# A change to a kernel

A Trainium2 kernel in Tile. Each change is traced through the code before it is run; then its result is given, and at the end why.

## The inputs

From the reference program:

~~~python
D_MODEL = 1024
BATCH = 1
SEQ = 256
DEPTH = 2
DN_HEAD_DIM = 128
DN_HEADS = D_MODEL // (2 * DN_HEAD_DIM)
DN_WIDTH = DN_HEADS * DN_HEAD_DIM
DN_CONV = 5
DN_CHUNK = 64
HG_EXPAND = 128
HG_HEAD_DIM = 128
HG_HEADS = D_MODEL // (2 * HG_HEAD_DIM)
HG_KEY_WIDTH = HG_HEADS * HG_EXPAND
HG_VAL_WIDTH = HG_HEADS * HG_HEAD_DIM
HG_CHUNK = 32
D_FF = 2816
FFN_CONV = 3
EPS = 1e-6
IN_SIZES = (3 * DN_WIDTH, DN_WIDTH, 2 * DN_HEADS, 2 * DN_HEADS,
            HG_KEY_WIDTH, HG_KEY_WIDTH, HG_KEY_WIDTH, HG_VAL_WIDTH, HG_VAL_WIDTH,
            D_MODEL, D_MODEL)
IN_COLS = 4 * DN_WIDTH + 4 * DN_HEADS + 3 * HG_KEY_WIDTH + 2 * HG_VAL_WIDTH + 2 * D_MODEL
HEAD_DIM = 64
N_HEADS = D_MODEL // HEAD_DIM
A_KV_HEADS = 4
CMP_BLOCK = 32
CMP_STRIDE = 16
CMP_HIDDEN = 256
SEL_BLOCK = 64
N_SELECT = 16
WINDOW_A = 512
QUERY_BLOCK = 128
B_KV_HEADS = 2
WINDOW_B = 128
N_A_LAYERS = max(1, DEPTH // 2)
CONV_WIDTH = 3
ROPE_THETA = 10000.0
NEG = -1e30
FORCE = 1e6
def setup_inputs(seed=0):
    out = dict(first_inputs(seed))
    for name, value in second_inputs(seed + 1).items():
        if name != "x":
            out[name + "_2"] = value
    return out
def setup_inputs(seed=0):
    import zlib
    import numpy as np
    out = dict(_drawn_inputs(seed))
    spreads = {}
    factors = {'dn_norm': 4.406,
     'hg_norm': 4.816,
     'ffn_conv_bias': 3.147,
     'norm_attn_2': 6.011,
     'norm_ffn_2': 2.77,
     'kv_norm_2': 8.0,
     'b_sinks_2': 9.368,
     'ffn_conv_b_2': 2.82,
     'final_norm_2': 8.061}
    for name, (base, spread) in spreads.items():
        noise = np.random.default_rng([zlib.crc32(name.encode()), seed]).standard_normal(out[name].shape)
        drawn = base * np.exp(spread * noise) if base else spread * noise
        out[name] = jnp.asarray(drawn.astype(out[name].dtype))
    for name, factor in factors.items():
        out[name] = (out[name] * factor).astype(out[name].dtype)
    return out
~~~

## The kernel

This version passes the check below. Parts that the changes do not touch are left out, as marked.

~~~python
from contextlib import ExitStack, contextmanager
import numpy as np
import concourse.bass as bass
import concourse.tile as tile
from concourse import mybir
from concourse._compat import with_exitstack
F32 = mybir.dt.float32
F32R = mybir.dt.float32r
AF = mybir.ActivationFunctionType
ALU = mybir.AluOpType
AX = mybir.AxisListType
PSUM = bass.MemoryType.PSUM
P = 128
S = 256
D = 1024
KD = D // P
FF = 2816
KF = FF // P
EPS = 1e-6
DEPTH = 2
HD = 4
# ... lines 22 to 28 stand in the diff
OFF = 64
def _const_parts():
    i = np.arange(P)
    parts = {}
    parts["ident"] = np.eye(P, dtype=np.float32)
    parts["ones"] = np.ones((P, P), np.float32)
    parts["eps"] = np.full((P, 1), EPS, np.float32)
    parts["lnqs"] = np.full((P, 1), -0.5 * np.log(128.0), np.float32)
    r, c = i[:, None], i[None, :]
    parts["um"] = r <= c
    parts["lm"] = r >= c
    parts["us"] = r < c
    parts["ls"] = r > c
    parts["nm0"] = np.where(r <= c, 0.0, NEG)
    parts["nm1"] = np.where(r <= c, 0.0, -NEG)
    t = np.arange(32)[None, :]
    for L in (16, 8, 4, 2, 1):
        parts[f"h{L}"] = ((r % 32) // (2 * L) == t // (2 * L)) & ((r % 32) // L != t // L)
    parts["h0"] = (r % 32) == t
    parts["cau"] = np.where(c <= r, 0.0, NEG)
    parts["band"] = np.where(c > r, 0.0, NEG)
    parts["bandcau"] = np.concatenate([parts.pop("band"), parts["cau"]], axis=1)
    parts["zcau"] = np.concatenate([np.zeros((P, P)), parts["cau"]], axis=1)
    half = 32
    inv = (np.float32(10000.0) ** (-np.arange(half, dtype=np.float32) / np.float32(half))).astype(np.float32)
    for n, pos in (("", np.arange(S)), ("c", np.arange(NB) * 16 + 31)):
        ang = (pos.astype(np.float32)[None, :] * inv[:, None]).astype(np.float32)
        cs, sn = np.cos(ang).astype(np.float32), np.sin(ang).astype(np.float32)
        parts["cos" + n] = np.concatenate([cs] * 4, axis=0)
        parts["sin" + n] = np.concatenate([-sn, sn, -sn, sn], axis=0)
    cv, cn = [], []
    for q in range(2):
        ok = (np.arange(16) * 16 + 31)[None, :] <= (i + q * P)[:, None]
        ok = ok & (np.arange(16) < NB)[None, :]
# ... lines 63 to 73 stand in the diff
        cols, arrays = 0, []
        for n, a in parts.items():
            h = 2 if n in LATE else 0 if a.shape[1] <= 8 or n in FIRST else 1
            if h != g:
                continue
            off[n] = (g, cols, a.shape[1])
            cols += a.shape[1]
            arrays.append(np.ascontiguousarray(a, dtype=np.float32))
        groups.append(np.concatenate(arrays, axis=1))
    return off, groups
def _chan(a):
    return a.reshape(a.shape[0] // P, P).T
def _blocks(w, cb=128):
    k, c = w.shape
    return np.ascontiguousarray(w.reshape(k // P, P, c // cb, cb).transpose(2, 1, 0, 3))
class K:
    def __init__(self, tc, ctx, offs, ins):
        self.tc, self.nc, self.ctx, self.offs, self.ins = tc, tc.nc, ctx, offs, ins
        nc = self.nc
        self.table, self.group, self.split = None, [], []
        e = ctx.enter_context
        self.cp = e(tc.tile_pool(name="cp", bufs=1))
        self.xp = e(tc.tile_pool(name="xp", bufs=1))
        self.sp = e(tc.tile_pool(name="sp", bufs=2))
        self.wp = e(tc.tile_pool(name="wp", bufs=1))
        self.dp = e(tc.tile_pool(name="dp", bufs=1, space=bass.MemoryType.DRAM))
        self.psd = e(tc.tile_pool(name="psd", bufs=2, space=PSUM))
        self.psn = e(tc.tile_pool(name="psn", bufs=1, space=PSUM))
        self.cst = {}
        self.consts(0, self.cp, nc.scalar)
        self.x = self.xp.tile([P, KD, S], F32, name="x")
        self.sum_on, self.fetched, self.ready, self.ahead = nc.gpsimd, [], [], 0
        self.warm()
        for k0, k1 in ((0, 2), (2, 4), (4, 8)):
            nc.sync.dma_start(self.x[:, k0:k1], ins["x"][:, k0:k1])
            if k0 == 0:
                self.fetched.append(self.fetch(ins["win"][0][0], KD, P))
        self.norm_tiles()
        self.fill(self.xp)
    def norm_tiles(self):
        self.xh = self.xp.tile([P, KD, S], F32R, name="xh", tag="xh", bufs=1)
        self.xl = self.xp.tile([P, KD, S], F32R, name="xl", tag="xl", bufs=1)
    def fill(self, pool):
        t = pool.tile([P, OFF // 4], F32, name="fill")
        self.nc.gpsimd.memset(t[:, :1], 0.0)
    def warm(self):
        nc = self.nc
        z = self.cp.tile([P, P], F32, name="wz")
        nc.vector.memset(z, 0.0)
        ps = self.psn.tile([P, 512], F32, name="pn", tag="pn")
        for i in range(14):
            nc.tensor.matmul(ps[:, :P], z, z, start=True, stop=True)
    def fetch(self, src, kc, cols):
# ... lines 127 to 141 left out
    def c(self, name):
        g, o, w = self.offs[name]
        return self.cst[g][:, o : o + w]
    def weight(self, src, kc, cols):
# ... lines 146 to 150 left out
        with self.tc.high_priority(self.ahead):
            self.split = [nc.scalar.copy(hi[:, :n], raw[:, :n])]
            nc.vector.tensor_sub(lo[:, :n], raw[:, :n], hi[:, :n].bitcast(F32))
        return hi[:, :n].rearrange("p (k c) -> p k c", c=cols), lo[:, :n].rearrange("p (k c) -> p k c", c=cols)
    def mm3(self, out, whi, wlo, xs, kc, c0, k0=0, first=True, last=True, n=P):
        nc = self.nc
        xh, xl = xs
        for k in range(kc):
            a, b = whi[:, k, c0 : c0 + n], wlo[:, k, c0 : c0 + n]
            nc.tensor.matmul(out, a, xh[:, k0 + k, :], start=first and k == 0, stop=False)
            nc.tensor.matmul(out, a, xl[:, k0 + k, :], start=False, stop=False)
            nc.tensor.matmul(out, b, xh[:, k0 + k, :], start=False, stop=last and k == kc - 1)
# ... lines 163 to 190 left out
    def rsqrt(self, ms):
        nc = self.nc
        n = ms.shape[-1]
        r, y, t = [self.sp.tile([P, 4], F32, name=v, tag=v)[:, :n] for v in ("rcol", "rs", "rt")]
# ... lines 195 to 202 left out
    def norm_end(self, bc=True):
        nc = self.nc
        ps = self.psn.tile([P, 512], F32, name="pn", tag="pn")
        for s, sqs in self.acc.items():
            for j in range(2):
                o = 2 * s + j
                for i, sq in enumerate(sqs):
# ... lines 210 to 212 left out
        nc.vector.tensor_scalar(ms[:, :2], ps[:, :2], 1.0 / D, EPS, ALU.mult, ALU.add)
        if n > 2:
            nc.vector.tensor_scalar(ms[:, 2:], ps[:, 2:4], 1.0 / D, None, ALU.mult)
# ... lines 216 to 218 left out
        if bc:
            self.rbc = self.sp.tile([P, S], F32, name="rbc", tag="rbc")
            nc.scalar.copy(self.rbc, self.rows(self.rcol, ps[:, S:]))
    def rows(self, col, pb):
        nc = self.nc
        dg = self.sp.tile([P, 2, P], F32, name="dg", tag="sq", bufs=3)
        for j in range(2):
            nc.vector.tensor_scalar_mul(dg[:, j, :], self.c("ident"), col[:, j : j + 1])
# ... lines 227 to 240 left out
        self.tc.add_manual_dep(ins.ins, after.ins.name, info, reason="table order")
    def rbc2(self):
        return self.rbc.rearrange("p (o t) -> p o t", o=1).to_broadcast([P, 2, S])
# ... lines 244 to 254 left out
    def proj_down(self, wsrc, act, kc, nxt, fin=None):
        self.norm_begin(nxt is not None)
        parts = [(k, min(8, kc - k)) for k in range(0, kc, 8)]
# ... lines 258 to 260 left out
        for j, c in seq:
            if c == 0:
                pts[j] = self.psa.tile([P, 512], F32, name="pa", tag="pa")
            pa, (k0, n) = pts[j], parts[c]
            whi, wlo = self.weight(wsrc[j][:, k0 : k0 + n, :], n, P)
            self.mm3(pa[:, :S], whi, wlo, act, n, 0, k0, c == 0, c == len(parts) - 1)
# ... lines 267 to 272 left out
    def ffn(self, blk, l, nxt, fin=None, out=None):
# ... lines 274 to 277 left out
        with self.phase("ffn", 2 if fin else 0) as fp, self.tc.tile_pool(name="ffna", bufs=2, space=PSUM) as self.psa:
            if fin:
                fin = fin[0], fp.tile([P, 2, D], F32, name="y")
# ... lines 281 to 295 left out
            def split(j, sg, after):
                c = nc.scalar.copy(ah[:, j, :], sg)
# ... lines 298 to 301 left out
            for j in range(KF):
                pt = self.psd.tile([P, 512], F32, name="pu", tag="pd")
                for q in range(2):
                    whi, wlo = self.weight(wup[2 * j + q], KD, P)
                    self.mm3(pt[:, q * S : (q + 1) * S], whi, wlo, (self.xh, self.xl), KD, 0)
                gu = self.sp.tile([P, 2, S], F32, name="gu", tag="gu", bufs=3)
                nc.vector.tensor_mul(gu, pt.rearrange("p (o t) -> p o t", o=2), self.rbc2())
# ... lines 309 to 325 left out
    def ps(self, name="ps"):
        return self.pph.tile([P, 512], F32, name=name, tag="px")
# ... lines 328 to 349 left out
    def pair(self, src, b):
        pt = self.psd.tile([P, 512], F32, name="pu", tag="pd")
        for q in range(2):
            whi, wlo = self.ready.pop(0) if self.ready else self.weight(src[2 * b + q], KD, P)
            self.mm3(pt[:, q * S : (q + 1) * S], whi, wlo, (self.xh, self.xl), KD, 0)
        return pt.rearrange("p (o t) -> p o t", o=2)
    def tl(self, tag, shape, bufs=1, dt=F32):
# ... lines 357 to 368 left out
    def conv_pair(self, l, pt, chs):
        nc = self.nc
        g = self.sp.tile([P, 2, S], F32, name="gq", tag="gu", bufs=3)
        nc.vector.tensor_mul(g, pt, self.rbc2())
        out = self.tl("cv", [2, S], 6)
        for j, ch in enumerate(chs):
# ... lines 375 to 389 left out
    def _mixer1(self, l, nxt):
# ... lines 391 to 422 left out
        od, oh = self.gated_norm(o_dn + o_hg, z, (f"dnn{l}", f"hgn{l}"))
# ... lines 424 to 426 left out
        def gate(j):
            gates.append([self.scaled_pair(w, 16 + 4 * n + j, "cv", 6) for n in range(2)])
# ... lines 429 to 432 left out
        for j in range(4):
# ... lines 434 to 438 left out
            for n, (ww, o) in enumerate(((wd, od), (wh, oh))):
                pt = self.psd.tile([P, 512], F32, name="pbr", tag="pd")
                for u in range(2):
                    for k in range(2):
                        self.mm3(pt[:, u * S : (u + 1) * S], ww[0][:, 2 * k : 2 * k + 2], ww[1][:, 2 * k : 2 * k + 2], o[k], 2, u * P, 0, k == 0, k == 1)
                m = self.sp.tile([P, 2, S], F32, name="mt", tag="gu", bufs=3)
                nc.vector.tensor_mul(m, pt.rearrange("p (o t) -> p o t", o=2), gates[j][n])
# ... lines 446 to 448 left out
            nc.scalar.copy(h, ms[0])
# ... lines 450 to 453 left out
    def proj_out(self, wsrc, act, nxt):
        self.norm_begin(nxt is not None)
        parts = list(zip(*act))
        n = KD // len(parts)
        for j in range(KD // 2):
            pt = self.psd.tile([P, 512], F32, name="po", tag="pd")
            for q in range(2):
                whi, wlo = self.weight(wsrc[2 * j + q], KD, P)
                for kk, a in enumerate(parts):
                    self.mm3(pt[:, q * S : (q + 1) * S], whi[:, n * kk : n * kk + n], wlo[:, n * kk : n * kk + n], a, n, 0, 0, kk == 0, kk == len(parts) - 1)
            for q in range(2):
                self.residual(2 * j + q, pt[:, q * S : (q + 1) * S], nxt)
        self.norm_end()
    def gated_norm(self, o, z, wn):
# ... lines 468 to 478 left out
        for n, tags in enumerate((("kkq", "eu"), ("no", "yy"))):
            th, tlo = [self.tl(t, [HD, S], 1, F32R) for t in tags]
            res = []
            for hp in range(2):
# ... lines 483 to 488 left out
                nc.scalar.copy(hi, r)
# ... lines 490 to 493 left out
    def ba(self, l):
        nc = self.nc
        mp = self.mp
        pv = self.small(self.ins["wba"][l], 16)
        t = lambda n: mp.tile([P, 2, 8], F32, name=n)
        b8 = lambda a: a.rearrange("p (o n) -> p o n", o=1).to_broadcast([P, 2, 8])
# ... lines 500 to 519 left out
        ps = self.ps()
        pg = ps[:, :32].rearrange("p (k c n) -> p k c n", k=2, c=2)
        for k, (f, b) in enumerate((("um", "lm"), ("ls", "us"))):
            for d, m in enumerate((f, b)):
# ... lines 524 to 528 left out
        pt = self.ps()
        nc.tensor.transpose(pt[:16, :P], self.gc.rearrange("p a h d c -> p (a h d c)"), self.c("ident"))
        row = mp.tile([P, P], F32, name="grow")[:16]
        nc.vector.tensor_copy(row, pt[:16, :P])
# ... lines 533 to 538 left out
    def delta_pair(self, hp, qks, v):
        nc = self.nc
        ident = self.c("ident")
# ... lines 542 to 560 left out
        for hh in range(2):
# ... lines 562 to 577 left out
            nc.scalar.copy(kq, ps.rearrange("p (c n t) -> p c n t", c=2, n=2))
# ... lines 579 to 584 left out
            for c in range(2):
                nc.tensor.transpose(ch(ps, c), eu[:, 4 * hh + 2 + c], ident)
# ... lines 587 to 589 left out
            for c in range(2):
                nc.tensor.transpose(ch(ps, c), ch(v[:, hh], c), ident)
                nc.tensor.transpose(ch(ps, 2 + c), ch(ks, c), ident)
            nc.scalar.copy(vt[:, 2 * hh : 2 * hh + 2], ps[:, :S].rearrange("p (c n) -> p c n", c=2))
# ... lines 594 to 601 left out
        for step in range(4):
            for hh in range(2):
                h = 2 * hp + hh
                ks = qks[hh][:, 1]
                for d in range(2):
                    ca, cb = d, 1 - d
                    vv = vb if d else vt
                    st = wt if d else w
                    q0 = 4 * hh + 2 * d
                    vn = sbs[hh][d]
                    ev = lambda o, i, c: (nc.scalar.copy(o, i) if d else nc.scalar.activation(o, i, AF.Copy, scale=self.beta[:, c, h : h + 1]))
                    ps = self.ps()[:, :P]
                    if step == 0:
                        nc.tensor.matmul(ps, st[:, q0 + ca], vv[:, 2 * hh + ca], start=True, stop=True)
                        ev(vn[:, 0], ps, ca)
                    elif step == 1:
                        nc.tensor.matmul(ps, kd[:, 2 * hh + ca], vn[:, 0], start=True, stop=True)
                        nc.scalar.copy(vn[:, 2], ps)
                    elif step == 2:
                        nc.tensor.matmul(ps, ch(ks, cb), vn[:, 2], start=True, stop=True)
                        nc.vector.scalar_tensor_tensor(vv[:, 2 * hh + cb], ps, self.neg[:, cb, 4 * d + h : 4 * d + h + 1], vv[:, 2 * hh + cb], ALU.mult, ALU.add)
                    else:
                        nc.tensor.matmul(ps, st[:, q0 + cb], vv[:, 2 * hh + cb], start=True, stop=True)
                        ev(vn[:, 1], ps, cb)
        for hh in range(2):
            po = self.ps("po")
            for c in range(2):
                f, b = sbs[hh]
                nc.tensor.matmul(ch(po, c), f[:, c], pp[:, 4 * hh + c], start=True, stop=False)
                nc.tensor.matmul(ch(po, c), b[:, 1 - c], pp[:, 4 * hh + 2 + c], start=False, stop=False)
                nc.tensor.matmul(ch(po, c), sbs[hh][1 - c][:, 2], qg[:, 2 * hh + 1 - c], start=False, stop=True)
            nc.scalar.copy(od[:, hh], po[:, :S])
        yield od
    def bcast(self, m, n):
        return m.rearrange("p (o t) -> p o t", o=1).to_broadcast([P, n, P])
    def invert(self, nn):
        nc = self.nc
        mp = self.mp
        ident = self.c("ident")
# ... lines 641 to 644 left out
        for i in range(4):
            a, o = slice(32 * i, 32 * i + 32), 32 * i
            nc.scalar.copy(w[a, :, o : o + 32], up[a])
# ... lines 648 to 653 left out
        nc.scalar.copy(z[64:], pv[64:])
# ... lines 655 to 665 left out
    def blocks32(self, nn):
        nc = self.nc
        up, lo = [self.tl(t, [8, 32]) for t in ("up", "lo")]
        nc.gpsimd.tensor_copy(up, self.c("h0").rearrange("p (a t) -> p a t", a=1).to_broadcast([P, 8, 32]))
        flat = lambda t: t.rearrange("p q t -> p (q t)")
        view = lambda p: p[:, :S].rearrange("p (q t) -> p q t", q=8)
        for L in (1, 2, 4, 8, 16):
            mk = self.c(f"h{L}").bitcast(mybir.dt.uint32).rearrange("p (a t) -> p a t", a=1).to_broadcast([P, 8, 32])
            z = self.tl("z32", [8, 32])
            if L == 1:
                for i in range(4):
                    a, o = slice(32 * i, 32 * i + 32), 32 * i
# ... lines 678 to 682 left out
            for q in range(8):
                for i in range(4):
                    a, o = slice(32 * i, 32 * i + 32), 32 * i
                    nc.tensor.matmul(pz[a, q], nn[a, q, o : o + 32], lo[a, q], start=True, stop=True)
            nc.scalar.mul(z, pz, -1.0)
            for q in range(8):
                for i in range(4):
                    a = slice(32 * i, 32 * i + 32)
# ... lines 691 to 694 left out
    def merge32(self, nn, w, wt, up, lo):
        nc = self.nc
        z = self.tl("z32", [8, 32])
        px, py, pz = [self.ps()[:, :S].rearrange("p (q t) -> p q t", q=8) for _ in range(3)]
        for q in range(8):
            for i in range(2):
                a, b, o = slice(64 * i, 64 * i + 32), slice(64 * i + 32, 64 * i + 64), 64 * i
                nc.tensor.matmul(pz[b, q], nn[a, q, o + 32 : o + 64], lo[a, q], start=True, stop=True)
        for i, copy in enumerate((nc.vector.tensor_copy, nc.scalar.copy)):
            b = slice(64 * i + 32, 64 * i + 64)
            copy(z[b], pz[b])
        d2 = lambda t: t.rearrange("p (h d c) t -> p h d c t", h=2, d=2)
        for q in range(8):
            for i in range(2):
                a, b, o = slice(64 * i, 64 * i + 32), slice(64 * i + 32, 64 * i + 64), 64 * i
# ... lines 710 to 719 left out
    def hgrn(self, l, hp, hq, fr, iv):
# ... lines 721 to 752 left out
        def tot(d, first, L):
            return tots[d][L].rearrange("p (n e o) -> p n e o", e=2, o=1)[:, :, 0 if first else 1].to_broadcast([P, D1 // (2 * L), L])
        ac = self.tl("ac", [4, 32])
        def level(kt, qt, mask):
            ps = self.ps()
            pv = ps[:, :P].rearrange("p (h c t) -> p h c t", h=2, c=2)
            for h in range(2):
                for b in range(8):
                    nc.tensor.matmul(pv[32 * (b % 4) : 32 * (b % 4) + 32, h, b // 4], kt(h, 32 * b), qt(h, 32 * b), start=True, stop=True)
            pv = ps[:, :P].rearrange("p (g t) -> p g t", t=32)
            if mask is None:
                nc.scalar.copy(ac, pv)
            else:
                mk = self.c(mask).bitcast(mybir.dt.uint32).rearrange("p (a t) -> p a t", a=1).to_broadcast([P, 4, 32])
# ... lines 767 to 770 left out
        while L <= 128:
            if L < 128:
                kc = self.tl("kc", [2, S], 2)
                nc.scalar.copy(
# ... lines 775 to 779 left out
            elif L == 32:
# ... lines 781 to 787 left out
                nc.scalar.copy(s32, pv)
            else:
# ... lines 790 to 793 left out
                if L == 64:
# ... lines 795 to 798 left out
                    nc.scalar.copy(o, ps.rearrange("p (h c t) -> p h c t", h=2, c=2))
# ... lines 800 to 816 left out
        for j in range(4):
            o = bass.AP(tensor=a.tensor, offset=a[32 * j : 32 * j + 32].offset + 32 * j, ap=[[a.ap[0][0], 32], [512, 2], [384, 2], [1, 32]])
            nc.scalar.copy(o, ac[32 * j : 32 * j + 32].rearrange("p (h c) t -> p h c t", c=2))
        og = self.tl("ohg", [2, S], 2)
        ps = self.ps()
# ... lines 822 to 825 left out
        nc.scalar.copy(og, ps.rearrange("p (h t) -> p h t", h=2))
        return og
    def small(self, src, n):
        nc = self.nc
        raw = self.wp.tile([P, KD, 48], F32, name="smr", tag="smr", bufs=1)[:, :, :n]
        hi = self.wp.tile([P, WT], F32R, name="smh", tag="whi", bufs=HILO).rearrange("p (k c) -> p k c", c=P)
        lo = self.wp.tile([P, WT], F32R, name="sml", tag="wlo", bufs=HILO).rearrange("p (k c) -> p k c", c=P)
        nc.scalar.dma_start(raw, src)
        nc.gpsimd.memset(hi.bitcast(F32), 0.0)
        nc.gpsimd.memset(lo.bitcast(F32), 0.0)
        nc.scalar.copy(hi[:, :, :n], raw)
        nc.vector.tensor_sub(lo[:, :, :n], raw, hi[:, :, :n].bitcast(F32))
        pt = self.psd.tile([P, 512], F32, name="pba", tag="pd")
        self.mm3(pt[:, :S], hi, lo, (self.xh, self.xl), KD, 0)
        bs = self.sp.tile([P, S], F32, name="bs", tag="sq", bufs=3)[:n]
        nc.vector.tensor_mul(bs, pt[:n, :S], self.rbc[:n])
        ps = self.ps()
        for c in range(2):
            nc.tensor.transpose(ps[:, c * n : c * n + n], bs[:, c * P : (c + 1) * P], self.c("ident")[:n, :n])
        return ps[:, : 2 * n].rearrange("p (c n) -> p c n", c=2)
    def rope_tables(self, scaled):
        nc = self.nc
        out = []
        for n in ("cos", "sin"):
            t = self.mp.tile([P, S], F32, name="r" + n)
            nc.vector.tensor_mul(t, self.c(n), self.rbc)
            out.append(t)
        if scaled:
            for n in range(2):
                t = self.mp.tile([P, S], F32, name=f"rq{n}")
                nc.vector.tensor_scalar_mul(t, out[n], 0.125)
                out.append(t)
        return out
    def rope(self, dst, src, cs, sn, n):
        nc = self.nc
        w = src.shape[-1]
        sw = self.mp.tile([P, 2, S], F32, name="sw", tag="sw", bufs=2)[:, :n, :w]
        bc = lambda a: a.rearrange("p (o t) -> p o t", o=1).to_broadcast([P, n, w])
        t = self.mp.tile([P, 2, S], F32, name="rt", tag="rt", bufs=2)[:, :n, :w]
        nc.vector.tensor_mul(t, src, bc(sn))
        nc.vector.tensor_mul(dst, src, bc(cs))
        for b in range(4):
            o = b ^ 1
            nc.sync.dma_start(sw[32 * b : 32 * b + 32], t[32 * o : 32 * o + 32])
        nc.vector.tensor_sub(dst, dst, sw)
    def softmax_rows(self, sv, mask, init, st, idx, c):
        nc = self.nc
        w = (c + 1) * P
        pr = self.mp.tile([P, 512], F32, name="prb", tag="prb", bufs=4)
        for m, i in enumerate(idx):
            s = sv[:, m * w : (m + 1) * w]
            nc.vector.tensor_tensor_reduce(pr[:, m * w : (m + 1) * w], s, mask, -1.0, init[m], ALU.add, ALU.min, st[:, 0, i : i + 1])
        for m, i in enumerate(idx):
            self.act(pr[:, m * w : (m + 1) * w], pr[:, m * w : (m + 1) * w], AF.Exp, bias=st[:, 0, i : i + 1], scale=-1.0, accum_out=st[:, 1, i : i + 1])
        pt = self.ps()
        nb = len(idx) * (c + 1)
        for m in range(nb):
            nc.tensor.transpose(pt[:, m * P : (m + 1) * P], pr[:, m * P : (m + 1) * P], self.c("ident"))
# ... lines 884 to 898 stand in the diff
        with self.phase(name, 3) as mp, t(name=name + "s", bufs=2, space=PSUM) as self.psc:
            yield mp
    def nsa(self, nxt, mid=False):
        with self.attention("nsa") as mp:
            self._nsa(mp, nxt, mid)
    def scores(self, name="sc"):
        return self.psc.tile([P, 512], F32, name=name, tag="sc")
    def _nsa(self, mp, nxt, mid):
        nc = self.nc
        cos, sin, cosq, sinq = self.rope_tables(True)
        w = self.ins["awin"]
        qf, qs = {}, {}
        def query(n):
            f = qf[n] = mp.tile([P, 2, S], F32, name="qf", tag="qf", bufs=2)
            self.rope(f, self.pair(w, 4 + n), cosq, sinq, 2)
            t = qs[n] = mp.tile([P, 2, 2, S], F32R, name="qs", tag="qs", bufs=2)
            for hf in range(2):
# ... lines 916 to 922 stand in the diff
        gts = mp.tile([P, 2, 48], F32, name="gts")
        gcm = mp.tile([P, 2, 16], F32, name="gcm")
        part = {}
        def keys(b):
            kf = mp.tile([P, 2, S], F32, name="kf", tag="qf", bufs=2)
            self.rope(kf, self.pair(w, 2 + b), cos, sin, 2)
            for hf in range(2):
                a = slice(64 * hf, 64 * hf + 64)
                for d in range(2):
                    nc.scalar.copy(kh[hf][64 * d : 64 * d + 64, :, b], kf[a])
                for d in range(2):
                    nc.vector.tensor_sub(kl[hf][64 * d : 64 * d + 64, :, b], kf[a], kh[hf][a, :, b].bitcast(F32))
        def gates(_):
            self.act(gts, self.small(self.ins["awg"], 48), AF.Exp, scale=-1.0)
            nc.vector.tensor_scalar_add(gts, gts, 1.0)
            nc.vector.reciprocal(gts, gts)
            for c in range(2):
                nc.vector.tensor_scalar_mul(gcm[:, c], gts[:, c].rearrange("p (h b) -> p h b", b=3)[:, :, 0], self.c("cv")[:, c : c + 1])
        def blocks(n):
            part[n] = self.nsa_blocks(mp, n)
        def compress(_):
            part["kv"] = self.nsa_compress(mp, part)
            part["o"] = [mp.tile([P, KD * S], F32R, name=t, tag="big", bufs=2).rearrange("p (k t) -> p k t", k=KD) for t in ("oh", "ol")]
# ... lines 946 to 954 stand in the diff
        }
        for step in NSA_ORDER.split():
            steps[step[0]](int(step[1:]))
        oh, ol = part["o"]
        self.proj_out(self.ins["awo"], ([oh], [ol]), nxt)
    def nsa_unit(self, n, c, q, kh, kl, vv, gts, ot):
        nc = self.nc
# ... lines 962 to 968 stand in the diff
            g = 2 * gp + hf
            idx = []
            for r, _ in units:
                o = sv[:, len(idx) * nk : (len(idx) + 2) * nk].rearrange("p (b n) -> p b n", b=2)
                for i, k in enumerate((kh, kl)):
                    nc.tensor.matmul(o, q[:, hf, r, c * P : (c + 1) * P], k[hf][:, gp, :, :nk], start=i == 0, stop=i == 1)
# ... lines 975 to 991 stand in the diff
        if True:
            pt = self.pair(w, n)
            ct = mp.tile([P, 2, 256], F32, name="cT", tag="oc", bufs=2).rearrange("p a (b d) -> p (a b) d", d=P)
            rb = self.rbc.rearrange("p (t e) -> p e t", e=2)
            for hf in range(2):
                for par in range(2):
                    a, b = slice(64 * hf, 64 * hf + 64), slice(64 * par, 64 * par + 64)
                    src = pt[a].rearrange("p o (t e) -> p o e t", e=2)[:, :, par]
                    dst = ct[b].rearrange("p (o h) t -> p o h t", h=2)[:, :, hf]
                    nc.vector.tensor_mul(dst, src, rb[a, par].rearrange("p (o t) -> p o t", o=1).to_broadcast([64, 2, P]))
            bt = mp.tile([P, 16, 60], F32, name="bt", tag="bt", bufs=1)
            pos = self.c(f"pos{n}")
            win = bass.AP(tensor=ct.tensor, offset=ct.offset, ap=[ct.ap[0], [1, 16], [P, 4], [8, NB]])
            nc.gpsimd.tensor_add(bt.rearrange("p l (g n) -> p l g n", g=4), win, pos.rearrange("p (l o u) -> p l o u", o=1, u=1).to_broadcast([P, 16, 4, NB]))
            bs = mp.tile([P, KD * S], F32R, name="bs", tag="big", bufs=2)[:, : 16 * 120].rearrange("p (l a n) -> p l a n", l=16, a=2)
            nc.scalar.copy(bs[:, :, 0], bt)
            nc.vector.tensor_sub(bs[:, :, 1], bt, bs[:, :, 0].bitcast(F32))
            return bs.rearrange("p l a n -> p l (a n)")
    def nsa_compress(self, mp, blk):
        nc = self.nc
        w2 = self.c("w2").rearrange("p (v c n) -> p v c n", v=2, c=2)
        hid = []
        for n in range(2):
            ph = self.ps()
            for b in range(4):
                ws = self.weight(self.ins["aw1"][n][b], 4, 256)
                for k in range(4):
                    for i in range(2):
                        nc.tensor.matmul(ph[:120, :256], blk[n][:, 4 * b + k], ws[i][:, k], start=b + k + i == 0, stop=b + k + i == 7)
            hs = mp.tile([P, 2, P], F32, name="hs", tag="pct", bufs=2).rearrange("p a b -> p (a b)")
            nc.scalar.copy(hs[:120], ph[:120, :256])
            ht = mp.tile([P, 2, 60], F32, name=f"hid{n}")
            pt = self.ps()
            for hc in range(2):
                nc.tensor.matmul(pt[:, 64 * hc : 64 * hc + 60], hs[:120, hc * P : (hc + 1) * P], self.c("i60")[:120], start=True, stop=True)
            self.act(ht, pt[:, :P].rearrange("p (h n) -> p h n", h=2)[:, :, :60], AF.Gelu_apprx_tanh)
            hid.append(ht)
        kcr = mp.tile([P, 2, NB], F32, name="kcr")
        kc = mp.tile([P, 2, 32], F32, name="kc")
        nc.gpsimd.memset(kc, 0.0)
        pk = self.ps()
        pkv = pk[:, : 2 * NB].rearrange("p (a n) -> p a n", a=2)
        for g in range(4):
            for hc in range(2):
                nc.tensor.matmul(pkv[64 * (g % 2) : 64 * (g % 2) + 64, g // 2], w2[:, 0, hc], hid[0][:, hc, g * NB : (g + 1) * NB], start=hc == 0, stop=hc == 1)
        self.rope(kcr, pkv, self.c("cosc"), self.c("sinc"), 2)
        for hf in range(2):
            nc.vector.tensor_copy(kc[64 * hf : 64 * hf + 64, :, 16 * hf : 16 * hf + NB], kcr[64 * hf : 64 * hf + 64])
        vc = mp.tile([P, 2, 4, 64], F32, name="vc")
        nc.gpsimd.memset(vc, 0.0)
        self.pc = [mp.tile([P, 8, 32], F32, name=f"pc{c}") for c in range(2)]
        for t in self.pc:
            nc.gpsimd.memset(t, 0.0)
        pk = self.ps()
        for gp in range(2):
            for i in range(4):
                g = 2 * gp + i % 2
                for hc in range(2):
                    nc.tensor.matmul(pk[32 * i : 32 * i + NB, 64 * gp : 64 * gp + 64], hid[1][:, hc, g * NB : (g + 1) * NB], w2[:, 1, hc], start=hc == 0, stop=hc == 1)
        for i in range(4):
            nc.vector.tensor_copy(vc[32 * i : 32 * i + NB, :, i], pk[32 * i : 32 * i + NB, :P].rearrange("p (a b) -> p a b", a=2))
        return kc, vc
    def nsa_cmp(self, mp, n, q, kc, vc, gcm):
        nc = self.nc
        gp = n // 2
        b16 = lambda t: t.rearrange("p (h o) -> p h o", o=1).to_broadcast([P, 8, 16])
        sc = self.ps()
        for c in range(2):
            for r in range(2):
                o = (2 * c + r) * 32
                nc.tensor.matmul(sc[:, o : o + 32], q[:, r, c * P : (c + 1) * P], kc[:, gp], start=True, stop=True)
        sm = mp.tile([P, 8, 16], F32, name="scm", tag="scm", bufs=2)
        cn = self.c("cn").rearrange("p (c o n) -> p c o n", c=2, o=1).to_broadcast([P, 2, 4, 16])
        nc.vector.tensor_add(sm.rearrange("p (c u) n -> p c u n", c=2), sc[:, :P].rearrange("p (c u n) -> p c u n", c=2, n=16), cn)
        mx = mp.tile([P, 8], F32, name="cmx", tag="cmx", bufs=2)
        nc.vector.tensor_reduce(mx, sm, AX.X, ALU.max)
        nc.vector.tensor_sub(sm, sm, b16(mx))
        self.act(sm, sm, AF.Exp)
        sx = mp.tile([P, 8], F32, name="csx", tag="csx", bufs=2)
        nc.vector.tensor_reduce(sx, sm, AX.X, ALU.add)
        nc.vector.reciprocal(sx, sx)
        gv = bass.AP(tensor=gcm.tensor, offset=gcm.offset + 8 * gp + (2 * n) % 4, ap=[gcm.ap[0], [16, 2], [1, 2], [4, 2]])
        sv = sx.rearrange("p (c r f) -> p c r f", c=2, r=2)
        nc.vector.tensor_mul(sv, sv, gv)
        pc = self.pc[n % 2]
        nc.vector.tensor_mul(pc[:, :, :16], sm, b16(sx))
        ps = self.ps()
        for c in range(2):
            nc.tensor.transpose(ps[:, c * P : (c + 1) * P], pc[:, 4 * c : 4 * c + 4].rearrange("p g n -> p (g n)"), self.c("ident"))
# ... lines 1081 to 1090 stand in the diff
        pts = [self.psd.tile([P, 512], F32, name="pi", tag="pd") for _ in range(2)]
        for kk in range(4):
            whi, wlo = self.weight(src[kk], 2, 512)
            for c in range(2):
                for k in range(2):
                    kc = 2 * kk + k
                    a, b = self.xh[:, kc, c * P : (c + 1) * P], self.xl[:, kc, c * P : (c + 1) * P]
                    nc.tensor.matmul(pts[c], a, whi[:, k], start=kc == 0, stop=False)
                    nc.tensor.matmul(pts[c], a, wlo[:, k], start=False, stop=False)
                    nc.tensor.matmul(pts[c], b, whi[:, k], start=False, stop=kc == 7)
        for c in range(2):
            nc.scalar.activation(dst[:, c], pts[c], AF.Copy, scale=self.rcol[:, c : c + 1])
    def swa(self, nxt):
        with self.attention("swa") as mp:
            self._swa(mp, nxt)
    def _swa(self, mp, nxt):
        nc = self.nc
        ident = self.c("ident")
        cos, sin, cosq, sinq = self.rope_tables(True)
        kvh = mp.tile([P, KD, S], F32R, name="kvh")
        kvl = mp.tile([P, KD, S], F32R, name="kvl")
        for k in range(KD):
            w = self.c("kvn")[:, k : k + 1]
            nc.scalar.activation(kvh[:, k], self.x[:, k], AF.Copy, scale=w)
            nc.vector.scalar_tensor_tensor(kvl[:, k], self.x[:, k], w, kvh[:, k].bitcast(F32), ALU.mult, ALU.subtract)
        q = mp.tile([P, 8, S], F32, name="q")
        kt = mp.tile([P, 1, S], F32, name="kt")
        vv = mp.tile([P, 2, P], F32, name="vv")
        oh = mp.tile([P, KD, S], F32R, name="oh")
        ol = mp.tile([P, KD, S], F32R, name="ol")
# ... lines 1121 to 1127 stand in the diff
            pt = self.psd.tile([P, 512], F32, name="pu", tag="pd")
            for n in range(2):
                whi, wlo = self.weight(self.ins["bwkv"][n], KD, P)
                self.mm3(pt[:, n * S : (n + 1) * S], whi, wlo, (kvh, kvl), KD, 0)
            self.rope(kt, pt[:, :S].rearrange("p (o t) -> p o t", o=1), cos, sin, 1)
            vf = mp.tile([P, S], F32, name="vf")
            nc.vector.tensor_mul(vf, pt[:, S:], self.rbc)
            ps = self.ps()
# ... lines 1136 to 1151 stand in the diff
            for r in range(2):
# ... lines 1153 to 1171 stand in the diff
        nc.scalar.copy(row, self.rows(self.rmid, self.ps()[:, :S]))
        for k in range(KD):
            nc.gpsimd.tensor_mul(self.x[:, k, :], self.x[:, k, :], row)
    def finish_chunk(self, k, wname, y):
        nc = self.nc
        t = self.sp.tile([P, S], F32, name="yt", tag="yt", bufs=2)
        nc.scalar.activation(t, self.x[:, k, :], AF.Copy, scale=self.c(wname)[:, k : k + 1])
        ps = self.ps("ptf")
        for j in range(2):
            nc.tensor.transpose(ps[:, j * P : (j + 1) * P], t[:, j * P : (j + 1) * P], self.c("ident"))
        nc.scalar.copy(y[:, :, k * P : (k + 1) * P], ps[:, :S].rearrange("p (j c) -> p j c", j=2))
    def finish_rows(self, y, out):
        nc = self.nc
        h = D // 2
        for j in range(2):
            for e in range(2):
                v = y[:, j, e * h : (e + 1) * h]
                if e:
                    nc.scalar.activation(v, v, AF.Copy, scale=self.rcol[:, j : j + 1])
                else:
                    nc.vector.tensor_scalar_mul(v, v, self.rcol[:, j : j + 1])
                nc.sync.dma_start(out[j * P : (j + 1) * P, e * h : (e + 1) * h], v)
    def finish(self, wname, out):
        with self.phase("fin", 2) as yp:
            y = yp.tile([P, 2, D], F32, name="y")
            for k in range(KD):
                self.finish_chunk(k, wname, y)
            self.finish_rows(y, out)
def prepare(inputs):
    a = {k: np.asarray(v) for k, v in inputs.items()}
    parts = _const_parts()
    norms = {}
    for l in range(DEPTH):
        norms[f"mix{l}"] = a["mix_norm"][l]
        norms[f"ffn1_{l}"] = a["ffn_norm"][l]
        norms[f"att{l}"] = a["norm_attn_2"][l]
        norms[f"ffn2_{l}"] = a["norm_ffn_2"][l]
    norms["fin1"] = a["final_norm"]
    norms["fin2"] = a["final_norm_2"]
    norms["kvn"] = a["kv_norm_2"]
    for n, v in norms.items():
        parts[n] = _chan(v)
    for l in range(DEPTH):
        for blk, w, b in ((1, a["ffn_conv"][l], a["ffn_conv_bias"][l]), (2, a["ffn_conv_w_2"][l], a["ffn_conv_b_2"][l])):
            z = np.concatenate([w, b[None]], axis=0)
            ch = z.shape[1] // P
            parts[f"fc{blk}_{l}"] = z.reshape(4, ch, P).transpose(2, 1, 0).reshape(P, ch * 4)
    for l in range(DEPTH):
        z = a["dn_conv"][l]
        parts[f"dnc{l}"] = z.reshape(5, 12, P).transpose(2, 1, 0).reshape(P, 60)
        parts[f"dtb{l}"] = np.broadcast_to(a["dn_dt_bias"][l].reshape(1, 8), (P, 8))
        parts[f"alog{l}"] = np.broadcast_to(a["dn_a_log"][l].reshape(1, 8), (P, 8))
# ... lines 1224 to 1227 left out
    parts["w2"] = a["a_cmp_w2_2"][0].reshape(2, 2, P, 64).transpose(2, 0, 1, 3).reshape(P, 256)
    swh = np.stack([np.arange(8), 8 + np.arange(8)], axis=1).reshape(-1)
    nsh = np.concatenate([np.stack([b + np.arange(4), b + 4 + np.arange(4)], axis=1).reshape(-1) for b in (0, 8)])
    parts["sink"] = np.broadcast_to(a["b_sinks_2"][0][swh][None], (P, 16))
    parts["hglb"] = a["hg_lb_logits"].reshape(DEPTH * 2 * HD, P).T
    offs, groups = _pack(parts)
    ins = {f"cst{g}": v for g, v in enumerate(groups)}
# ... lines 1235 to 1249 left out
    hcols = lambda hs: (hs[:, None] * 64 + np.arange(64)[None, :]).reshape(-1)
# ... lines 1251 to 1254 left out
    vv = np.concatenate([sec(4), sec(6)], axis=1)
    ins["awvv"] = np.ascontiguousarray(vv.reshape(4, 2, P, 512).transpose(0, 2, 1, 3))
# ... lines 1257 to 1314 left out
def kernel(**inputs):
# ... lines 1316 to 1321 left out
    out = nc.dram_tensor("out", (S, D), F32, kind="ExternalOutput").ap()
# ... lines 1323 to 1325 left out
    return r.results[0]["out"].reshape(1, S, D)
~~~

## The check

Each version is built for the chip and then run in the instruction-level simulator with its race detector on. The run must end, and the outputs must be finite and agree with the reference within bounds. A version can fail by a data race, a semaphore race, a deadlock, NaN or inf, wrong values, a read of memory that it has not written, or a refusal by the build. The simulator fills memory that was never written with NaN and refuses most reads of bytes that still belong to an earlier tile. Tile gives a tile its slot at its first write; tiles of one tag take their slots in the order in which the code first writes them, while other ready work may be reordered; a deadlock over slots is found when the kernel is built.

## Change 1, to the kernel above

~~~diff
--- before.py
+++ after.py
@@ -22,7 +22,7 @@
 NB = 15
 NEG = -1e30
 WT = 1024
-SWA_ORDER = "q0 q1 q2 k0 u1 u3 q3 u0 u2 u5 u4 j0 u6 u7 j1 j2 j3"
+SWA_ORDER = "q0 q1 q2 k0 u1 u3 q3 u0 u2 u5 u4 u6 u7"
 NSA_ORDER = "b1 b0 k0 k1 q0 v0 g0 x0 q1 u1 u0 c0 q2 u3 c1 u2 j0 j1 u5 u4 c2 q3 u7 u6 c3 j2 j3 s0"
 RAW = 4
 HILO = 4
@@ -63,11 +63,12 @@
         cv.append(ok[:, :1])
         cn.append(np.where(ok, 0.0, NEG))
     parts["i60"] = r % 60 == np.arange(60)[None, :]
+    parts["ex"] = r == 2 * (np.arange(512) // P) + np.arange(512) % P // 64
     parts["cv"] = np.concatenate(cv, axis=1)
     parts["cn"] = np.concatenate(cn, axis=1)
     return parts
 FIRST = ("ident", "ones", "hglb", "dnc0")
-LATE = ("cau", "bandcau", "zcau", "cos", "sin", "cosc", "sinc", "i60", "cv", "cn", "fc2_0", "fc2_1", "pos0", "pos1", "w2", "sink")
+LATE = ("cau", "bandcau", "zcau", "cos", "sin", "cosc", "sinc", "i60", "ex", "cv", "cn", "fc2_0", "fc2_1", "pos0", "pos1", "w2", "sink")
 def _pack(parts):
     off, groups = {}, []
     for g in range(3):
@@ -884,15 +885,22 @@
         ptb = self.mp.tile([P, 4, P], F32, name="ptb", tag="ptb", bufs=3)
         nc.scalar.copy(ptb[:, :nb], pt[:, : nb * P].rearrange("p (n t) -> p n t", n=nb))
         return ptb
-    def channel_major(self, ot, oh, ol, n):
+    def over_channels(self, rr, n):
         nc = self.nc
         pt = self.ps()
-        for r in range(2):
-            for c in range(2):
-                nc.tensor.transpose(pt[:, (2 * r + c) * P : (2 * r + c + 1) * P], ot[:, c, (2 * n + r) * P : (2 * n + r + 1) * P], self.c("ident"))
-        v = pt.rearrange("p (r t) -> p r t", r=2)
-        nc.scalar.copy(oh[:, 2 * n : 2 * n + 2], v)
-        nc.vector.tensor_sub(ol[:, 2 * n : 2 * n + 2], v, oh[:, 2 * n : 2 * n + 2].bitcast(F32))
+        nc.tensor.transpose(pt[: 2 * n, :P], rr, self.c("ident"))
+        rw = self.mp.tile([8, P], F32, name="rw", tag="rw", bufs=2)[: 2 * n]
+        nc.scalar.copy(rw, pt[: 2 * n, :P])
+        pt = self.ps()
+        for i in range(n):
+            nc.tensor.matmul(pt[:, i * P : (i + 1) * P], self.c("ex")[: 2 * n, i * P : (i + 1) * P], rw, start=True, stop=True)
+        rt = self.mp.tile([P, 4, P], F32, name="rwt", tag="rwt", bufs=2)[:, :n]
+        nc.scalar.copy(rt, pt[:, : n * P].rearrange("p (i t) -> p i t", i=n))
+        return rt
+    def split_out(self, v, oh, ol):
+        nc = self.nc
+        nc.scalar.copy(oh, v)
+        nc.vector.tensor_sub(ol, v, oh.bitcast(F32))
     @contextmanager
     def attention(self, name):
         t = self.tc.tile_pool
@@ -916,7 +924,7 @@
                 a, o = slice(64 * hf, 64 * hf + 64), slice(64 - 64 * hf, 128 - 64 * hf)
                 nc.scalar.copy(t[a, hf], f[a])
                 nc.vector.tensor_sub(t[o, hf], f[a], t[a, hf].bitcast(F32))
-        ot = mp.tile([P, 2, D], F32, name="ot")
+        ot = {}
         oc = {}
         kh, kl = [[mp.tile([P, 2, 2, S], F32R, name=f"{t}{hf}") for hf in range(2)] for t in ("kh", "kl")]
         vv = mp.tile([P, 2, 512], F32, name="vv")
@@ -946,9 +954,10 @@
         def cmp(n):
             oc[n] = self.nsa_cmp(mp, n, qf[n], *part["kv"], gcm)
         def join(n):
-            o = ot[:, :, n * 256 : (n + 1) * 256]
+            o = ot[n]
             nc.vector.tensor_add(o, o, oc[n])
-            self.channel_major(ot, *part["o"], n)
+            oh, ol = part["o"]
+            self.split_out(o, oh[:, 2 * n : 2 * n + 2], ol[:, 2 * n : 2 * n + 2])
         steps = {
             "k": keys, "q": query, "b": blocks, "v": lambda _: self.tok_major(self.ins["awvv"], vv), "g": gates, "x": compress, "c": cmp, "j": join,
             "u": lambda n: self.nsa_unit(n // 2, n % 2, qs[n // 2], kh, kl, vv, gts, ot), "s": lambda _: self.mid_scale() if mid else None,
@@ -962,7 +971,7 @@
         gp = n // 2
         nk = (c + 1) * P
         st = self.sp.tile([P, 2, 8], F32, name="st", tag="st", bufs=4)
-        po = self.psn.tile([P, 512], F32, name="po", tag="pn")
+        po = self.psn.tile([P, 512], F32, name="po", tag="pn").rearrange("p (b r t) -> p b r t", b=2, r=2)
         for units in ([(r, hf) for r in range(2)] if c == 0 else [(r, hf)] for r in range(c + 1) for hf in range(2)):
             sv = self.scores()
             hf = units[0][1]
@@ -975,17 +984,19 @@
                 idx += [4 * b + 2 * r + hf for b in range(2)]
             ptb = self.softmax_rows(sv, self.c("zcau") if c else self.c("cau"), [-NEG] * 4, st, idx, c)
             for m, i in enumerate(idx):
-                v = (4 * (i // 4) + g) * 64
+                b, r = i // 4, i // 2 % 2
+                v = (4 * b + g) * 64
                 for k in range(c + 1):
-                    nc.tensor.matmul(po[:, 64 * i : 64 * i + 64], ptb[:, m * (c + 1) + k], vv[:, k, v : v + 64], start=k == 0, stop=k == c)
+                    nc.tensor.matmul(po[64 * hf : 64 * hf + 64, b, r], vv[:, k, v : v + 64], ptb[:, m * (c + 1) + k], start=k == 0, stop=k == c)
         rr = self.sp.tile([P, 8], F32, name="rr", tag="rr", bufs=4)
         nc.vector.reciprocal(rr, st[:, 1])
         gv = bass.AP(tensor=gts.tensor, offset=gts[:, c].offset + 24 * gp + 3 * ((2 * n) % 4) + 1, ap=[gts.ap[0], [1, 2], [3, 2], [12, 2]])
         nc.vector.tensor_mul(rr.rearrange("p (b r f) -> p b r f", b=2, r=2), rr.rearrange("p (b r f) -> p b r f", b=2, r=2), gv)
-        tm = self.mp.tile([P, 2, S], F32, name="tm", tag="tm", bufs=1).rearrange("p a (b d) -> p (a b) d", d=64)
-        nc.vector.tensor_mul(tm, po.rearrange("p (u d) -> p u d", d=64), rr.rearrange("p (u o) -> p u o", o=1).to_broadcast([P, 8, 64]))
-        o = ot[:, c, n * 256 : (n + 1) * 256].rearrange("p (u d) -> p u d", d=64)
-        nc.vector.tensor_add(o, tm[:, :4], tm[:, 4:])
+        rt = self.over_channels(rr, 4).rearrange("p (b r) t -> p b r t", b=2)
+        nc.vector.tensor_mul(rt, po, rt)
+        if n not in ot:
+            ot[n] = self.mp.tile([P, 2, S], F32, name="ot", tag="ot", bufs=2)
+        nc.vector.tensor_add(ot[n][:, :, c * P : (c + 1) * P], rt[:, 0], rt[:, 1])
     def nsa_blocks(self, mp, n):
         nc = self.nc
         w = self.ins["awin"]
@@ -1081,10 +1092,10 @@
         pt = mp.tile([P, 2, P], F32, name="pct", tag="pct", bufs=2)
         nc.scalar.copy(pt, ps[:, :S].rearrange("p (c t) -> p c t", c=2))
         ps = self.ps()
-        for c in range(2):
-            nc.tensor.matmul(ps[:, c * S : (c + 1) * S], pt[:, c], vc[:, gp].rearrange("p u d -> p (u d)"), start=True, stop=True)
+        for r in range(2):
+            nc.tensor.matmul(ps[:, r * S : (r + 1) * S], vc[:, gp, 2 * r : 2 * r + 2].rearrange("p u d -> p (u d)"), pt.rearrange("p c t -> p (c t)"), start=True, stop=True)
         oc = mp.tile([P, 2, 256], F32, name="oc", tag="oc", bufs=2)
-        nc.scalar.copy(oc, ps.rearrange("p (c d) -> p c d", c=2))
+        nc.scalar.copy(oc, ps.rearrange("p (r t) -> p r t", r=2))
         return oc
     def tok_major(self, src, dst):
         nc = self.nc
@@ -1121,7 +1132,6 @@
         sk = self.c("sink")
         nsk = mp.tile([P, 16], F32, name="nsk")
         nc.vector.tensor_scalar_mul(nsk, sk, -1.0)
-        ot = mp.tile([P, 2, D], F32, name="ot")
         def query(n):
             self.rope(q[:, 2 * n : 2 * n + 2], self.pair(self.ins["bwq"], n), cosq, sinq, 2)
         def keys(_):
@@ -1136,16 +1146,16 @@
             for c in range(2):
                 nc.tensor.transpose(ps[:, c * P : (c + 1) * P], vf[:, c * P : (c + 1) * P], ident)
             nc.scalar.copy(vv, ps[:, :S].rearrange("p (c n) -> p c n", c=2))
-        steps = {"q": query, "k": keys, "u": lambda n: self.swa_unit(n // 2, n % 2, q, kt, vv, nsk, ot), "j": lambda n: self.channel_major(ot, oh, ol, n)}
+        steps = {"q": query, "k": keys, "u": lambda n: self.swa_unit(n // 2, n % 2, q, kt, vv, nsk, oh, ol)}
         for step in SWA_ORDER.split():
             steps[step[0]](int(step[1:]))
         self.proj_out(self.ins["bwo"], ([oh], [ol]), nxt)
-    def swa_unit(self, n, c, q, kt, vv, nsk, ot):
+    def swa_unit(self, n, c, q, kt, vv, nsk, oh, ol):
         nc = self.nc
         nk = (c + 1) * P
         sk = self.c("sink")
         st = self.sp.tile([P, 2, 8], F32, name="st", tag="st", bufs=4)
-        po = self.psn.tile([P, 512], F32, name="po", tag="pn")
+        po = self.psn.tile([P, 512], F32, name="po", tag="pn")[:, :S].rearrange("p (r t) -> p r t", r=2)
         for hf in range(2):
             a = slice(64 * hf, 64 * hf + 64)
             sv = self.scores()
@@ -1153,19 +1163,17 @@
                 nc.tensor.matmul(sv[:, r * nk : (r + 1) * nk], q[a, 2 * n + r, c * P : (c + 1) * P], kt[a, 0, :nk], start=True, stop=True)
             idx = [2 * r + hf for r in range(2)]
             ptb = self.softmax_rows(sv, self.c("bandcau") if c else self.c("cau"), [nsk[:, 4 * n + i : 4 * n + i + 1] for i in idx], st, idx, c)
-            for r, u in enumerate(idx):
-                for k in range(c + 1):
-                    nc.tensor.matmul(po[:, 64 * u : 64 * u + 64], ptb[:, r * (c + 1) + k], vv[:, k, 64 * hf : 64 * hf + 64], start=k == 0, stop=k == c)
+            for k in range(c + 1):
+                nc.tensor.matmul(po[a], vv[:, k, a], ptb[:, k : 2 * (c + 1) : c + 1], start=k == 0, stop=k == c)
         rr = self.sp.tile([P, 8], F32, name="rr", tag="rr", bufs=4)
         nc.vector.tensor_add(rr[:, :4], st[:, 0, :4], sk[:, 4 * n : 4 * n + 4])
         self.act(rr[:, :4], rr[:, :4], AF.Exp)
         nc.vector.tensor_add(rr[:, :4], rr[:, :4], st[:, 1, :4])
         nc.vector.reciprocal(rr[:, 4:], rr[:, :4])
-        nc.vector.tensor_mul(
-            ot[:, c, n * 256 : (n + 1) * 256].rearrange("p (u d) -> p u d", d=64),
-            po[:, :256].rearrange("p (u d) -> p u d", d=64),
-            rr[:, 4:].rearrange("p (u o) -> p u o", o=1).to_broadcast([P, 4, 64]),
-        )
+        rt = self.over_channels(rr[:, 4:], 2)
+        nc.vector.tensor_mul(rt, po, rt)
+        t = slice(c * P, (c + 1) * P)
+        self.split_out(rt, oh[:, 2 * n : 2 * n + 2, t], ol[:, 2 * n : 2 * n + 2, t])
     def mid_scale(self):
         nc = self.nc
         row = self.sp.tile([P, S], F32, name="rrow", tag="yt", bufs=2)
~~~

### Trace

1. Hunks in order.
- `SWA_ORDER` loses `j0..j3`.
- `_const_parts` gains `ex`, and `LATE` names it (group 2, 512 columns).
- `channel_major` is replaced by `over_channels` (two `self.ps()` banks, new tags `rw` and `rwt`, two slots each) and `split_out`.
- `_nsa`: `ot` becomes a dict, and `join` works on `ot[n]`.
- `nsa_unit`: `po` is viewed `[P, b, r, t]`, the operands of the value matmul swap, `tm` goes, and tag `ot` arrives with two slots.
- `nsa_cmp`: operands swap, giving `oc` as `[P, r, t]`.
- `_swa`/`swa_unit`: `ot` goes, and `oh`/`ol` are written per unit.

2. The constant. `r` is `[128, 1]` and the right side has 512 entries, so the array is `[128, 512]`. Column 0 gives 0, column 64 gives 1, column 128 gives 2, column 511 gives 2*3 + 127//64 = 7. `_pack` sends it to group 2 through `LATE` and converts it to float32 beside `i60`, which already lives there. `self.c("ex")` finds its offset in `self.offs`. The DMA of the group comes from the packed array, so the bytes are written with the rest of the group that supplies `cos`, read earlier in the same phases.

3. Does `over_channels(rr, 4)` give the right factor? The transpose takes `[128, 8]` with a 128-square identity into `pt[:8, :P]`, so row k holds `rr[t, k]`. `rw` has 8 partitions and `[: 2 * n]` is all 8. For i=0, `ex[:8, 0:128]` is K=8, M=128; output partition m receives row 0 for m<64 and row 1 above. For i=3 the rows are 6 and 7. With i = 2b + r and f = m//64 this is `rr[4b + 2r + f]`, the numbering of `idx += [4 * b + 2 * r + hf ...]`. Both operands start at partition 0, and one output is 128 columns, within a bank. Four outputs fill 512 columns exactly, each a closed group, so a later `start` that clears the bank's bits harms no open sum.

4. With n=2, the call passes `rr[:, 4:]`, four columns written by `reciprocal(rr[:, 4:], rr[:, :4])`. The transpose fills `pt[:4]`, `rw` is cut to 4 rows, and `ex[:4]` for i=0,1 picks rows 0 to 3. The returned `rt` is `[P, 2, P]`, both blocks written. No unwritten byte of `rw` or `rwt` is read.

5. `nsa_unit`, c=0. The generator yields two unit lists, hf=0 and hf=1; for hf=1, `idx` = [1, 5, 3, 7]. For m=0, i=1: b=0, r=0; m=2, i=3: b=0, r=1; m=3, i=7: b=1, r=1. The matmul has `vv[:, 0, v:v+64]` as stationary (K=128 keys, M=64) and `ptb[:, m]` as moving (128 keys by 128 queries), output `po[64:128, b, r]`, `[64, 128]`. Could rebinding `r` upset the outer loops? The generator's `r` has its own scope, and `for r, _ in units` has ended before the assignment. `hf` still comes from `units[0][1]`.

6. Same function, c=1. Each list is one unit; for (r=1, hf=0), `idx` = [2, 6], and m=1 reads `ptb` blocks 2 and 3 for k=0,1. The target is `po[0:64, 1, 1]`. `start` at k=0 clears bits over the bank in quadrants 0 and 1, yet every other group there has already finished its k loop, and TensorE matmuls complete in program order. Eight groups over i=0..7 cover both halves of all four (b, r) blocks, so the product reads only written PSUM.

7. Evacuation. `tensor_mul(rt, po, rt)` has one PSUM and one SBUF input, legal on VectorE, which may take only one tensor from PSUM. All three are `[P, 2, 2, 128]`, and the in-place access is element for element. The sum over b writes `ot[n][:, :, c*128:(c+1)*128]`, shape `[P, 2, 128]`. Both SBUF inputs start at partition 0.

8. Can two `ot` slots deadlock? Order: u1 and u0 fill `ot[0]`; u3 and u2 fill `ot[1]`; j0 and j1 read both; u5 then first-writes `ot[2]`; u7 writes `ot[3]` into the slot of `ot[1]`; j2 and j3 end. Every slot demanded has its last reader earlier in the code. Both halves c=0 and c=1 are written before each `j`: u5/u4 before j2, u7/u6 before j3. `rw` and `rwt` are consumed inside the unit; the first `px` bank is released after the copy to `rw`, so the second `self.ps()` has no circular need.

9. `nsa_cmp`. `pt` holds row 32u + n, column (c, t), with u = 2r + f. `vc[:, gp, 2r:2r+2]` flattens to 128 columns 64f + d; block u is non-zero only on rows 32u to 32u+14, the remainder set by the memset. The product for r=1 therefore lands u=2 on partitions 0–63 and u=3 on 64–127. The moving operand is 256 wide, the output `ps[:, 256:512]`. The old `oc` was token-major; the new one has partition 64f+d and free (r, t), matching `ot[n]`. The branch gates remain inside `sx` and `rr`.

10. `join`. `o` and `oc[n]` are `[P, 2, 256]`, and `oh[:, 2n:2n+2]` is the same shape. The old transpose placed channel (2n+r)*128 + 64f + d at chunk 2n+r, partition 64f+d, which is the new location. The `big` tag still first-writes `oh` and `ol` at j0, after `compress` consumed both `bs` tiles. The lists j0..j3 fill all eight chunks before `proj_out`.

11. `swa_unit`. For c=1, `ptb[:, 0:4:2]` selects blocks 0 and 2 (k=0 for both r), and `ptb[:, 1:4:2]` selects 1 and 3. For c=0, `ptb[:, 0:2:1]` selects 0 and 1, the only blocks written. Output `po[a]` is `[64, 2, 128]`, 256 columns; `vv[:, k, a]` is the old 64-column range. Partitions 0–63 and 64–127 are separate quadrants, so the hf=1 start leaves the hf=0 data alone. `split_out` writes `oh[:, 2n:2n+2, t]`; units 0..7 appear once each in the new order, filling n=0..3, c=0,1 before `proj_out`. No `j` token remains to look up the missing key.

12. Row-tile conflict in PSUM? The K=8 matmuls of one bank all use partition 0 for the operands, hence the same row tile, and the K=128 ones write a different tile. Readers on ScalarE and VectorE are tied by tile dependencies per bank.

13. Space. `ex` adds 2 KiB. In nsa `ot` falls from 8 to 4 KiB, `tm` frees 2 KiB, `rwt` adds 4 KiB and `rw` 1 KiB: about 1 KiB net growth. In swa about 1 KiB is saved. Other phases that hold group 2 grow by 2 KiB. The phase code and pool totals are left out, so the sum cannot be formed; the growth is small.

14. Weighing. Index maps, shapes, accumulation groups and slot order all agree. The riskiest new access is the broadcast of `rr` through `ex`, closed by `2 * (np.arange(512) // P) + np.arange(512) % P // 64` against `4 * b + 2 * r + hf`. The remaining doubt is SBUF space. The forecast is that the version passes.

Verdict before the run: it passes the check (chance of passing: 88 in 100).

### Result

The version passed the check. It also gave the right result on a Trainium2 chip.

## Why change 1 passed

A near version was refused by the build:

~~~text
ValueError: Not enough space for pool "nsa" with 105.6875 kb per partition, max_allocated=0 in MemoryType.SB. There was 99.84375 kb per partition left
  Pool allocated at kernel.py:139
  line 1330, in kernel: build(tc, aps, out, offs, "all")
~~~

From that version to this one:

~~~diff
--- before.py
+++ after.py
@@ -925,5 +925,5 @@
                 nc.scalar.copy(t[a, hf], f[a])
                 nc.vector.tensor_sub(t[o, hf], f[a], t[a, hf].bitcast(F32))
-        ot = [mp.tile([P, 2, S], F32, name=f"ot{n}") for n in range(4)]
+        ot = {}
         oc = {}
         kh, kl = [[mp.tile([P, 2, 2, S], F32R, name=f"{t}{hf}") for hf in range(2)] for t in ("kh", "kl")]
@@ -993,7 +993,9 @@
         gv = bass.AP(tensor=gts.tensor, offset=gts[:, c].offset + 24 * gp + 3 * ((2 * n) % 4) + 1, ap=[gts.ap[0], [1, 2], [3, 2], [12, 2]])
         nc.vector.tensor_mul(rr.rearrange("p (b r f) -> p b r f", b=2, r=2), rr.rearrange("p (b r f) -> p b r f", b=2, r=2), gv)
-        tm = self.mp.tile([P, 2, 2, P], F32, name="tm", tag="tm", bufs=1)
-        nc.vector.tensor_mul(tm, po, self.over_channels(rr, 4).rearrange("p (b r) t -> p b r t", b=2))
-        nc.vector.tensor_add(ot[n][:, :, c * P : (c + 1) * P], tm[:, 0], tm[:, 1])
+        rt = self.over_channels(rr, 4).rearrange("p (b r) t -> p b r t", b=2)
+        nc.vector.tensor_mul(rt, po, rt)
+        if n not in ot:
+            ot[n] = self.mp.tile([P, 2, S], F32, name="ot", tag="ot", bufs=2)
+        nc.vector.tensor_add(ot[n][:, :, c * P : (c + 1) * P], rt[:, 0], rt[:, 1])
     def nsa_blocks(self, mp, n):
         nc = self.nc
~~~

The narrowest place is SBUF space in the `nsa` pool. In this version `ot` holds two slots of `[P, 2, S]` float32, 2 KiB each, so 4 KiB. The product is written in place by `nc.vector.tensor_mul(rt, po, rt)`, so no `tm` tile exists.

The near version kept four named `ot` tiles, 8 KiB, and a separate `tm` of `[P, 2, 2, P]`, 2 KiB. Its message asks for 105.6875 KiB where 99.84375 KiB is left, 5.84375 KiB too much. The differing lines return 4 + 2 = 6 KiB, which gives 99.6875 KiB and a margin of 0.15625 KiB, or 160 bytes, if the space left is the same in both. The rule comes from the message: a pool must fit in what the open pools leave.

Two `ot` slots suffice because `NSA_ORDER` puts `j0 j1` before `u5`, the first write of `ot[2]`. The `if n not in ot` line lets `u4` and `u6` reuse the tile of `u5` and `u7`. The in-place product is sound because output and SBUF input are the same elements in the same order, and only `po` comes from PSUM.

The values hold because `ex` selects row 2i + f, matching `4 * b + 2 * r + hf`.

The trace in hindsight. The forecast was right. Steps 3 to 11 decided the values and the slot order. Recounted, step 13 holds: `ot` 8 to 4 KiB, `tm` 2 KiB freed, `rwt` 4 KiB, `rw` 1 KiB and `ex` 2 KiB give 1 KiB net growth in nsa, and swa saves 1 KiB. That step rested on left-out pool totals and called the growth small, although the margin is 160 bytes by the message; the passing build settles it. Step 12 left cross-engine PSUM order to Tile's tracking, step 2 assumed the load of the constant group, whose lines are left out. The passing check and chip run settle both doubts for this version.

To carry over. When a change to an attention pool trades a whole-phase tile for rotating ones, add up tile bytes times slots against the space left, then check in the step order that each slot's last reader comes before the next first write.
